# A change to a kernel

A Trainium2 kernel in Tile. Each change is traced through the code before it is run; then its result is given, and at the end why.

## The inputs

From the reference program:

~~~python
D_MODEL = 1024
BATCH = 1
SEQ = 256
DEPTH = 2
FOX_HEADS = 4
FOX_HEAD_DIM = 64
MOBA_HEADS = 4
MOBA_HEAD_DIM = 64
MOBA_BLOCK = 256
MOBA_TOPK = 3
MOBA_Q_CHUNK = 32
MLA_HEADS = 8
MLA_NOPE_DIM = 64
MLA_ROPE_DIM = 32
MLA_V_DIM = 64
MLA_Q_RANK = 256
MLA_KV_RANK = 128
ROPE_THETA = 10000.0
T5_BUCKETS = 32
T5_MAX_DISTANCE = 128
Q_BLOCK = 128
D_FF = -(-8 * D_MODEL // (3 * 256)) * 256
RMS_EPS = 1e-6
FOX_W = FOX_HEADS * FOX_HEAD_DIM
MOBA_W = MOBA_HEADS * MOBA_HEAD_DIM
MLA_W = MLA_HEADS * MLA_V_DIM
MIX_WIDTH = FOX_W + MOBA_W + MLA_W
IN_SIZES = (FOX_W, FOX_W, FOX_W, FOX_HEADS, MOBA_W, MOBA_W, MOBA_W, MLA_Q_RANK, MLA_KV_RANK, MLA_ROPE_DIM)
IN_WIDTH = 3 * FOX_W + FOX_HEADS + 3 * MOBA_W + MLA_Q_RANK + MLA_KV_RANK + MLA_ROPE_DIM
DEPTH_2 = 4
CHUNK = 64
N_MIXERS = 3
NORM_EPS = 1e-6
N_SUBLAYER_NORMS = 6
HG_EXPAND = 128
HG_HEADS = D_MODEL // HG_EXPAND
HG_F_DIM = HG_HEADS * HG_EXPAND
HG_V_DIM = D_MODEL // HG_HEADS
HG_BLOCK = 16
HG_MID = HG_BLOCK // 2
def setup_inputs(seed=0):
    out = dict(first_inputs(seed))
    for name, value in second_inputs(seed + 1).items():
        if name != "x":
            out[name + "_2"] = value
    return out
def setup_inputs(seed=0):
    import zlib
    import numpy as np
    out = dict(_drawn_inputs(seed))
    spreads = {}
    factors = {}
    for name, (base, spread) in spreads.items():
        noise = np.random.default_rng([zlib.crc32(name.encode()), seed]).standard_normal(out[name].shape)
        drawn = base * np.exp(spread * noise) if base else spread * noise
        out[name] = __import__('jax').numpy.asarray(drawn.astype(out[name].dtype))
    for name, factor in factors.items():
        out[name] = (out[name] * factor).astype(out[name].dtype)
    return out
~~~

## The kernel

This version passes the check below. Parts that the changes do not touch are left out, as marked.

~~~python
import math
from contextlib import ExitStack, contextmanager
import numpy as np
import concourse.bass as bass
import concourse.tile as tile
from concourse import mybir
F32 = mybir.dt.float32
F32R = mybir.dt.float32r
BF16 = mybir.dt.bfloat16
I32 = mybir.dt.int32
AF = mybir.ActivationFunctionType
OP = mybir.AluOpType
PSUM = bass.MemoryType.PSUM
P = 128
S = 256
D = 1024
DFF = 2816
KC = D // P
EPS = 1e-6
BIG = 1e30
UNIT = 2080
LAM_INIT = 0.8 - 0.6 * math.exp(-0.3 * 1)
PK = {}
_n = 0
for _k, _w in (("c", 8), ("b_ada", 64), ("g_pre", 32), ("lb_raw", 32), ("gnorm", 2), ("pool_scale", 8)):
    PK[_k] = _n
    _n += _w
PKW = _n
CO = {}
_n = 0
for _k, _w in (("ident", 128), ("tri", 384), ("causal", 256), ("cos", 32), ("sin", 32), ("flip", 128),
               ("dist", 256), ("chunk", 256), ("intra", 128), ("invc", 64)):
    CO[_k] = (_n, _n + _w)
    _n += _w
COW = _n
def shape_constants():
    c = np.zeros((P, COW), np.float32)
    def put(k, a):
        lo, hi = CO[k]
        c[:, lo:hi] = a
# ... lines 41 to 58 left out
def t5_onehot():
    n = 255 - np.arange(256)
    nf = np.maximum(n, 16).astype(np.float32)
    large = 16 + (np.log(nf / np.float32(16)) / np.float32(math.log(128 / 16)) * np.float32(16)).astype(np.int32)
    large = np.minimum(large, 31)
    b = np.where(n < 16, n, large)
    oh = np.zeros((32, 384), np.float32)
    oh[b, np.arange(256)] = 1.0
    return oh
def build(nc, tc, a, upto=99):
    es = ExitStack()
    with es:
        _build(nc, tc, a, es, upto)
def _build(nc, tc, a, es, upto):
    pool = lambda n, b, **k: es.enter_context(tc.tile_pool(name=n, bufs=b, **k))
    consts = pool("consts", 1)
    stage = pool("stage", 3)
# ... lines 76 to 78 left out
    wp = pool("wp", 2)
    rp = pool("rows", 3)
    small = pool("small", 3)
    pp = pool("pp", 2, space=PSUM)
    def bank(tag):
        return pp.tile([P, 512], F32, name=f"bank_{tag}", bufs=4 if tag == "c" else 2)
    pk = consts.tile([P, PKW], F32, name="pk")
    nc.sync.dma_start(pk, a["pk"])
    ident = consts.tile([P, P], F32, name="ident")
    mhalf = consts.tile([P, 1], F32, name="mhalf")
    nc.gpsimd.memset(mhalf, -0.5)
    ones = consts.tile([P, 1], F32, name="ones")
    nc.gpsimd.memset(ones, 1.0)
    onesq = consts.tile([P, P], F32, name="onesq")
    nc.gpsimd.memset(onesq, 1.0)
    def const(pl, first, last, name, later=None):
        lo, hi = CO[first][0], CO[last][1]
        t = pl.tile([P, hi - lo], F32, name=name)
        load = lambda: nc.sync.dma_start(t, a["cst"][:, lo:hi])
        load() if later is None else later.append(load)
        return lambda k: t[:, CO[k][0] - lo:CO[k][1] - lo]
    def pkc(key, j, n):
        o = PK[key] + j
        return pk[:, o:o + n]
    xt = [xp.tile([P, D], F32, name=f"x{t}") for t in range(2)]
    def load_x():
        nc.sync.dma_start(ident, a["cst"][:, CO["ident"][0]:CO["ident"][1]])
        for t in range(2):
            nc.sync.dma_start(xt[t], a["x"][t * P:(t + 1) * P, :])
    last_silu = [None]
    def silu(out, in_):
        last_silu[0] = nc.scalar.activation(out, in_, AF.Silu)
    def mm(out, lhsT, rhs, start=True, stop=True):
        return nc.tensor.matmul(out, lhsT, rhs, start=start, stop=stop)
    def mm3(out, ah, al, bh, bl, start, stop):
        mm(out, ah, bh, start, False)
        mm(out, ah, bl, False, False)
        return mm(out, al, bh, False, stop)
    def split(hi, lo, src, eng=nc.vector):
        return (nc.scalar.activation(hi, src, AF.Copy),
                eng.tensor_tensor(lo, src, hi.bitcast(F32), op=OP.subtract))
    background = []
    pace = [0.0, 0.0, 0]
    def step():
        background.pop(0)()
    converted = [None, None]
    def unit(*aps, eng=nc.vector):
# ... lines 126 to 128 left out
        w = stage.tile([P, UNIT], F32, name="wst")
        hi = hl.tile([P, UNIT], F32R, name="whi")
        lo = hl.tile([P, UNIT], F32R, name="wlo")
# ... lines 132 to 134 left out
        c = m * n // 2
        c = min(m * n, max(c, 1024)) if m * n > 1040 else m * n
        for s in (slice(0, c), slice(c, m * n)):
            if s.start < s.stop:
                converted[:] = split(hi[:, s], lo[:, s], w[:, s], eng)
        pace[2] -= 1
        if pace[2] < 0:
            pace[0] += pace[1]
        while pace[0] >= 1 and background:
            pace[0] -= 1
            step()
        return v[1], v[2]
    def kview(w, lo, hi):
        return w.rearrange("(k p) n -> p k n", p=P)[:, :, lo:hi]
    def bcast(ap, n, pl, name, tag=None):
        t = pl.tile([P, n], F32, name=name, tag=tag or name)
        nc.gpsimd.dma_start(t, bass.AP(tensor=ap.tensor, offset=ap.offset, ap=[[0, P], [1, n]]))
        return t
    def junk():
        return wp.tile([P, 512], BF16, name="junk")
    def rstd_of(v, eps):
        n = v.shape[1]
        s = small.tile([P, 1], F32, name="ss")
        if n == 2:
            nc.vector.tensor_scalar(s, v[:, 0:1], v[:, 1:2], eps, op0=OP.add, op1=OP.add)
        else:
            nc.vector.tensor_scalar(s, v, eps, None, op0=OP.add)
        r = small.tile([P, 1], F32, name="rr")
        nc.gpsimd.tensor_tensor(r, s, mhalf, op=OP.pow)
        return r
    def rstd(pieces, scale, eps=EPS):
        acc = small.tile([P, len(pieces)], F32, name=f"acc{len(pieces)}")
        for j, p in enumerate(pieces):
            w = p.shape[-1]
            nc.scalar.activation(junk()[:, :w], p, AF.Square, scale=scale, accum_out=acc[:, j:j + 1])
        return rstd_of(acc, eps)
    def new_h():
        h = hp.tile([P, KC, S], F32R, name="hh")
        l = hp.tile([P, KC, S], F32R, name="hlo")
        return h, l
    def normal(xx, r, hf, g=None):
        s = slice(hf * 512, hf * 512 + 512)
        xn = wp.tile([P, 512], F32, name="xn")
        if g is not None:
            nc.vector.scalar_tensor_tensor(xn, xx[:, s], r, g[:, s], op0=OP.mult, op1=OP.mult)
        else:
            nc.vector.tensor_scalar(xn, xx[:, s], r, None, op0=OP.mult)
        return xn
    def rows_rstd(xx):
        return rstd([xx[:, :512], xx[:, 512:]], 1 / 32)
    def prenorm(xx, t, g=None):
        r = rows_rstd(xx)
        return [normal(xx, r, hf, g) for hf in range(2)]
    def flip_half(xn, order=None):
        pt = bank("c").rearrange("p (k t) -> p k t", k=4)
        for k in range(4):
            behind(nc.tensor.transpose(pt[:, k, :], xn[:, k * P:k * P + P], ident), order)
        return pt
    def put_half(pt, hf, hh, hlo, t, A=None, sh=None, scalar=False, order=None):
# ... lines 194 to 198 left out
        z = wp.tile([P, 512], F32, name="z", tag="xn").rearrange("p (k t) -> p k t", k=4)
# ... lines 200 to 207 left out
    def turn(xns, hh, hlo, t, order, A=None, sh=None):
        for hf in range(2):
            put_half(flip_half(xns[hf], order), hf, hh, hlo, t, A, sh, hf == 1)
    def postnorm(ys, xx, g, half):
        r = rstd(ys, (2 if half else 1) / 32, (4 if half else 1) * EPS)
        for hf in range(2):
            s = slice(hf * 512, hf * 512 + 512)
            z = wp.tile([P, 512], F32, name="xn")
            nc.vector.tensor_tensor(z, ys[hf], g[:, s], op=OP.mult)
            nc.vector.scalar_tensor_tensor(xx[:, s], z, r, xx[:, s], op0=OP.mult, op1=OP.add)
    def new_y(tags):
        return [[bank(tags[t]) for _ in range(2)] for t in range(2)], set()
    def add(ys, t, hs, ah, al, dh, dl, last=False):
        ts = slice(t * P, t * P + P)
        for c in range(2):
            for h in hs:
                s = slice(h * 512, h * 512 + 512)
                inst = mm3(ys[0][t][h], ah[:, c, ts], al[:, c, ts], dh[:, c, s], dl[:, c, s],
                    (t, h) not in ys[1], last and c == 1)
                ys[1].add((t, h))
        return inst
    def finish_y(ys, items, mid):
        for it in items[:-1]:
            add(ys, 0, (0, 1), *it)
        for h in range(2):
            add(ys, 0, (h,), *items[-1], last=True)
        for i, it in enumerate(items[:-1]):
            last = add(ys, 1, (0, 1), *it)
            if i == MID:
                mid(ys[0], last)
        for h in range(2):
            add(ys, 1, (h,), *items[-1], last=True)
        return ys[0]
    def rows2(w, j):
        return w[j * 256:(j + 1) * 256, :].rearrange("(c p) n -> p c n", p=P)
    latest = [None]
    def proj_fm(u, h, tag="a"):
        ps = bank(tag).rearrange("p (c t) -> p c t", c=2)
        for c in range(2):
            cs = slice(c * P, c * P + P)
            for k in range(KC):
                latest[0] = mm3(ps[:, c, :], u[0][:, k, cs], u[1][:, k, cs], h[0][:, k, :], h[1][:, k, :],
                    k == 0, k == KC - 1)
        return ps
    def proj_tm(us, h, t, ps, k=0):
        ts = slice(t * P, t * P + P)
        for u in us:
            for i in range(u[0].shape[1]):
                latest[0] = mm3(ps, h[0][:, k, ts], h[1][:, k, ts], u[0][:, i, :], u[1][:, i, :], k == 0, k == KC - 1)
                k += 1
        return ps
    def transposed(src, nch, dst_h, dst_l, c0, t, order=None):
        pt = bank("c")
        for k in range(nch):
            behind(nc.tensor.transpose(pt[:, k * P:k * P + P], src[:, k * P:k * P + P], ident), order)
        o = slice(t * P, t * P + P)
        split(dst_h[:, c0:c0 + nch, o], dst_l[:, c0:c0 + nch, o],
              pt[:, :nch * P].rearrange("p (k t) -> p k t", t=P))
    NF = DFF // 256
    HEAD, TAIL, MID = 2, 4, 2
    def swiglu(gu, dn, h, late, mid):
        with tc.tile_pool(name="ffn", bufs=2) as fp:
            def act():
                return (fp.tile([P, 2, S], F32R, name="ah", bufs=4), fp.tile([P, 2, S], F32R, name="al", bufs=4))
            def gate_up(i):
                return [unit(kview(gu, o + i * 256, o + i * 256 + 256)) for o in (0, DFF)]
# ... lines 274 to 277 left out
            def turns():
                while todo:
                    transposed(*todo.pop(0), order=latest[0])
            for t in range(2):
                for i in range(HEAD):
# ... lines 283 to 291 left out
                    s = fp.tile([P, 256], F32, name="st")
# ... lines 293 to 298 left out
            for i in range(HEAD, NF):
# ... lines 300 to 303 left out
                s = fp.tile([P, 2, S], F32, name="silu")
# ... lines 305 to 317 left out
    def softmax_scores(s, nb, scale, pl, out=None):
        p = out if out is not None else pl.tile([P, 384], F32, name="p")
        mn = small.tile([P, 2], F32, name="mn")
        sm = small.tile([P, 2], F32, name="sm")
        for t, (c, b) in enumerate(((slice(0, 128), slice(128, 256)), (slice(128, 384), slice(0, 256)))):
            nc.vector.tensor_tensor_reduce(p[:, c], s[:, c], nb[:, b], scale=-scale, scalar=3e38,
                                           op0=OP.add, op1=OP.min, accum_out=mn[:, t:t + 1])
        for t, c in enumerate((slice(0, 128), slice(128, 384))):
            expo(p[:, c], p[:, c], scale=-1.0, bias=mn[:, t:t + 1], accum_out=sm[:, t:t + 1])
        return p, sm
    def scores(qT, kT, extra=None):
        s = bank("b")
        mm(s[:, 0:128], qT[:, 0:128], kT[:, 0:128], True, extra is None)
        if extra:
            mm(s[:, 0:128], extra[0][:, 0:128], extra[1][:, 0:128], False, True)
        mm(s[:, 128:384], qT[:, 128:256], kT, True, extra is None)
        if extra:
            mm(s[:, 128:384], extra[0][:, 128:256], extra[1], False, True)
        return s
    def weighted(p, V, dv, pl, copy):
        pt = bank("c")
        for j in range(3):
            nc.tensor.transpose(pt[:, j * P:j * P + P], p[:, j * P:j * P + P], ident)
        pT = pl.tile([P, 384], F32, name="pT")
        copy(pT, pt[:, :384])
        o = bank("c")[:, :2 * dv].rearrange("p (t v) -> p t v", t=2)
        mm(o[:, 0, :], pT[:, 0:128], V(0))
        mm(o[:, 1, :], pT[:, 128:256], V(0), True, False)
        mm(o[:, 1, :], pT[:, 256:384], V(1), False, True)
        return o
    def project_out(wo, oT, order, mid):
        ys = new_y("ab")
        return finish_y(ys, [(oT[0][:, 2 * j:2 * j + 2, :], oT[1][:, 2 * j:2 * j + 2, :], *unit(rows2(wo, j)))
                             for j in order], mid)
    guard = [None]
    def behind(inst, earlier):
        if earlier is not None:
            tc.add_manual_dep(inst.ins, earlier.ins.name,
                              mybir.DependencyInfo(mybir.DependencyClass.NoSync, mybir.DependencyReason.DATA),
                              reason="order")
        return inst
    def expo(out, in_, **k):
        behind(nc.scalar.activation(out, in_, AF.Exp, **k), guard[0])
    def logn(out, in_, **k):
        behind(nc.scalar.activation(out, in_, AF.Ln, **k), guard[0])
    def log_exp_set():
        guard[0] = behind(nc.scalar.preload_act_table_set("natural_log_exp_and_others"), last_silu[0])
    def first_block(nxt):
        with ExitStack() as bs:
            bp = bs.enter_context(tc.tile_pool(name="blk1", bufs=1))
            sc = bp.tile([P, KC], F32, name="sc")
            silu(sc, pkc("c", 0, KC))
            grow = {}
            def ada_parts(l, j, hf, fin):
                acc = [None]
                def part(q):
                    def go():
                        if q == 0:
                            acc[0] = bp.tile([P, 512], F32, name="ada", bufs=2)
                        w = stage.tile([P, UNIT], F32, name="wst")
                        v = w[:, :2048].rearrange("p (k n) -> p k n", k=4)
                        c = j * D + hf * 512
                        nc.sync.dma_start(v, kview(a["w_ada"][l], c, c + 512)[:, 4 * q:4 * q + 4, :])
                        for i in range(4):
                            k = 4 * q + i
                            if k == 0:
                                nc.vector.tensor_scalar(acc[0], v[:, i, :], sc[:, k:k + 1], None, op0=OP.mult)
                            else:
                                nc.vector.scalar_tensor_tensor(acc[0], v[:, i, :], sc[:, k:k + 1], acc[0],
                                                               op0=OP.mult, op1=OP.add)
                        if q == 1:
                            fin(acc[0], hf)
                    return go
                return [part(q) for q in range(2)]
            free = ["c"]
            cols = {}
            def col(l, j, scale):
                out = []
                def fin(acc, hf):
                    if hf == 0:
                        out.append(bp.tile([P, KC], F32, name=f"col{j}_{l}"))
                    ps = bank(free[0])
                    for k in range(4):
                        mm(ps[:, k:k + 1], acc[:, k * P:k * P + P], ones[:, 0:1])
                    o = out[0][:, hf * 4:hf * 4 + 4]
                    i = {0: 0, 1: 1, 3: 2, 4: 3}[j]
                    nc.vector.tensor_tensor(o, ps[:, :4], pkc("b_ada", (l * 4 + i) * 8 + hf * 4, 4), op=OP.add)
                    if scale:
                        g = pkc("g_pre", (l * 2 + (j == 4)) * 8 + hf * 4, 4)
                        nc.vector.scalar_tensor_tensor(o, o, 1.0, g, op0=OP.add, op1=OP.mult)
                    if hf == 1:
                        cols[l, j] = out[0]
                return ada_parts(l, j, 0, fin) + ada_parts(l, j, 1, fin)
            def row(l, j, g):
                out = []
                def fin(acc, hf):
                    if hf == 0:
                        out.append(rp.tile([P, D], F32, name="row"))
                    s = slice(hf * 512, hf * 512 + 512)
                    bt = bcast(a["b_ada"][l, j * D + hf * 512:j * D + hf * 512 + 512], 512, wp, "xn")
                    gt = bcast(g[s], 512, wp, "xn")
                    ps = bank(free[0])
                    mm(ps, onesq, acc)
                    o = out[0][:, s]
                    nc.vector.tensor_tensor(o, ps, bt, op=OP.add)
                    nc.vector.tensor_tensor(o, o, gt, op=OP.mult)
                    if hf == 1:
                        grow[l, j] = out[0]
                return ada_parts(l, j, 0, fin) + ada_parts(l, j, 1, fin)
            def t5_diagonals():
                oh = wp.tile([32, 384], F32, name="oh", tag="xn")
                nc.sync.dma_start(oh, a["onehot"])
                tab = bp.tile([32, 4], F32, name="tab")
                nc.sync.dma_start(tab, a["t5_table"])
                ps = bank("a")
                mm(ps[:4, :384], tab, oh)
                bv = wp.tile([4, 384], F32, name="bv", tag="xn")
                nc.vector.tensor_scalar(bv, ps[:4, :384], 8.0, None, op0=OP.mult)
                nc.gpsimd.dma_start(a["scratch"], bv)
            def t5_bias():
                scr = a["scratch"]
                t5 = bp.tile([P, 4, S], F32, name="t5")
                flip = const(bp, "flip", "flip", "flip")("flip")
                for h2 in range(2):
                    fl = wp.tile([P, 2, S], F32, name="fl", tag="xn")
                    nc.sync.dma_start(fl, bass.AP(tensor=scr.tensor, offset=scr.offset + h2 * 768,
                                                  ap=[[1, P], [384, 2], [1, S]]))
                    ps = bank("a")
                    mm(ps, flip, fl.rearrange("p h k -> p (h k)"))
                    for h in range(2):
                        nc.vector.tensor_tensor(t5[:, h2 * 2 + h, :], ps[:, h * S:h * S + S], cst("causal"), op=OP.add)
                return t5
            load_x()
            t5_diagonals()
            h = new_h()
            for j in range(2):
                cols[0, j] = bp.tile([P, KC], F32, name=f"col{j}_0")
            def modulation(hf, tag):
                ps = bank(tag)
                for j in range(2):
                    acc = bp.tile([P, 512], F32, name="ada", bufs=2)
                    for q in range(2):
                        w = stage.tile([P, UNIT], F32, name="wst")
# ... lines 461 to 474 left out
            def modulated(hf, ps, order):
                for j in range(2):
                    o = cols[0, j][:, hf * 4:hf * 4 + 4]
                    behind(nc.vector.tensor_tensor(o, ps[:, 4 * j:4 * j + 4], pkc("b_ada", j * 8 + hf * 4, 4), op=OP.add),
                           order)
                o = cols[0, 1][:, hf * 4:hf * 4 + 4]
                nc.vector.scalar_tensor_tensor(o, o, 1.0, pkc("g_pre", hf * 4, 4), op0=OP.add, op1=OP.mult)
            rs = [rows_rstd(xt[t]) for t in range(2)]
            pts = []
            for hf in range(2):
                pts.append([])
                for t in range(2):
                    xn = wp.tile([P, 512], F32, name="xn")
# ... lines 488 to 492 left out
            def start(kh, on_scalar, on_vector):
                ps, order = sums.pop()
                modulated(kh, ps, order if kh else on_vector)
                for t in range(2):
                    put_half(pts[kh][t], kh, *h, t, cols[0, 1], cols[0, 0], t == 1, on_scalar)
                if kh == 0:
                    loads[0]()
                    sums.append(modulation(1, "c"))
            t5 = []
            background.extend(row(0, 2, a["g_mix_post"][0]) + col(0, 3, False) + col(0, 4, True))
            def have(d, k):
                while k not in d:
                    step()
                return d[k]
            def mixer(l):
                def body(h, late, mid):
                    pace[1:] = (1.4, 0.5)[l], 4
                    free[0] = "c"
                    if l == 1:
                        background.extend(col(1, 4, True))
                    return hybrid(l, h, late, mid, cst, t5, t5_bias)
                return (None, lambda t: prenorm(xt[t], t),
                        lambda xns, h, t, order: turn(xns, *h, t, order, A=have(cols, (l, 1)), sh=cols[l, 0]), body,
                        lambda ys, t: postnorm(ys[t], xt[t], have(grow, (l, 2)), False))
            def ffn(l):
                def body(h, late, mid):
                    pace[1:] = 0.7, 4
                    free[0] = "b"
                    background.extend(row(l, 5, a["g_ffn_post"][l]))
                    if l == 0:
                        background.extend(col(1, 0, False) + col(1, 1, True) + row(1, 2, a["g_mix_post"][1])
                                          + col(1, 3, False))
                    return swiglu(a["w_gate_up"][l], a["w_down"][l], h, late, mid)
                return (None, lambda t: prenorm(xt[t], t),
                        lambda xns, h, t, order: turn(xns, *h, t, order, A=have(cols, (l, 4)), sh=cols[l, 3]), body,
                        lambda ys, t: postnorm(ys[t], xt[t], have(grow, (l, 5)), False))
            subs = [mixer(0), ffn(0), mixer(1), ffn(1)]
            return run(subs[:upto], nxt, (h, start))
    def hybrid(l, h, late, mid, cst, t5, t5_bias):
        w = a["w_in"][l]
        log_exp_set()
        causal = cst("causal")
        tri = cst("tri")
        cos, sin = (cst(k).rearrange("p (t d) -> p t d", t=2) for k in ("cos", "sin"))
        with ExitStack() as ms:
            mp = ms.enter_context(tc.tile_pool(name="mix1", bufs=1))
            ap = ms.enter_context(tc.tile_pool(name="att1", bufs=2))
            def rope(dst, src, t, n, pl):
                sv = src.rearrange("p n (u d) -> p n u d", u=2)
                dv = dst.rearrange("p n (u d) -> p n u d", u=2)
                c4 = cos[:, t:t + 1, :].unsqueeze(1).to_broadcast([P, n, 2, 16])
                s4 = sin[:, t:t + 1, :].unsqueeze(1).to_broadcast([P, n, 2, 16])
                ta = pl.tile([P, n, 2, 16], F32, name=f"ra{n}", bufs=1)
                tb = pl.tile([P, n, 2, 16], F32, name=f"rb{n}", bufs=1)
                nc.vector.tensor_tensor(ta, sv, c4, op=OP.mult)
                nc.vector.tensor_tensor(tb, sv, s4, op=OP.mult)
                nc.vector.tensor_tensor(dv[:, :, 0, :], ta[:, :, 0, :], tb[:, :, 1, :], op=OP.subtract)
                nc.vector.tensor_tensor(dv[:, :, 1, :], ta[:, :, 1, :], tb[:, :, 0, :], op=OP.add)
            def w_half(kh, eng, *cs):
                return unit(*[kview(w, c, c + n)[:, 4 * kh:4 * kh + 4, :] for c, n in cs], eng=eng)
            def latents_w(kh, eng=nc.vector):
                return w_half(kh, eng, (1540, 416), (768, 4))
            def values_w(kh, eng=nc.vector):
                return w_half(kh, eng, (512, 256), (1284, 256))
            cqT = [mp.tile([P, 2, S], F32R, name=f"cqT{i}") for i in range(2)]
            ckT = [mp.tile([P, 1, S], F32R, name=f"ckT{i}") for i in range(2)]
            kr = mp.tile([P, 2, 32], F32, name="kr")
            vf = mp.tile([P, 2, S], F32, name="va")
            vm = mp.tile([P, 2, S], F32, name="vb")
            lf = mp.tile([P, 2, 4], F32, name="lf")
# ... lines 563 to 565 left out
            def half(u, kh, t, ps):
                proj_tm([u], h, t, ps, 4 * kh)
            def latents(t):
                if not gains:
                    gl = wp.tile([P, 388], F32, name="gl", tag="xn")
                    gains.extend((gl[:, 0:256], gl[:, 256:384], gl[:, 384:388]))
                    for dst, src in zip(gains, (a["g_q_lat"][l], a["g_kv_lat"][l], a["b_forget"][l])):
                        nc.sync.dma_start(dst, bass.AP(tensor=src.tensor, offset=src.offset,
                                                       ap=[[0, P], [1, src.shape[0]]]))
                gq, gkv, bf = gains
                ps = pl[t]
                lat = ap.tile([P, 384], F32, name="lat", tag="p")
                rq = rstd([ps[:, 0:256]], 1 / 16)
                rk = rstd([ps[:, 256:384]], 128 ** -0.5)
                nc.vector.scalar_tensor_tensor(lat[:, 0:256], ps[:, 0:256], rq, gq, op0=OP.mult, op1=OP.mult)
                nc.vector.scalar_tensor_tensor(lat[:, 256:384], ps[:, 256:384], rk, gkv, op0=OP.mult, op1=OP.mult)
                rope(kr[:, t:t + 1, :], ps[:, 384:416].unsqueeze(1), t, 1, ap)
                nc.vector.tensor_tensor(lf[:, t, :], ps[:, 416:420], bf, op=OP.add)
                return lat
            def turn_latents(lat, t):
                transposed(lat[:, 0:256], 2, cqT[0], cqT[1], 0, t, latest[0])
                transposed(lat[:, 256:384], 1, ckT[0], ckT[1], 0, t, latest[0])
            def values(t):
                nc.scalar.activation(vf[:, t, :], pv[t][:, 0:256], AF.Copy)
                nc.scalar.activation(vm[:, t, :], pv[t][:, 256:512], AF.Copy)
            def banks(t):
                pl[t] = bank("ab"[t])[:, :420]
                pv[t] = bank("ab"[t])
            if l == 0:
                lats = []
                for kh in range(2):
                    ul = latents_w(kh, nc.gpsimd if kh else nc.vector)
                    order = list(converted)
                    uv = values_w(kh, nc.gpsimd)
# ... lines 600 to 611 left out
            else:
                uls, uvs = [latents_w(kh) for kh in range(2)], [values_w(kh) for kh in range(2)]
                lat = None
                for t in range(2):
# ... lines 616 to 623 left out
                    lat = latents(t)
                    half(uvs[1], 1, t, pv[t])
                    values(t)
                turn_latents(lat, 1)
            o_tok = [mp.tile([P, D], F32, name=f"o{t}") for t in range(2)]
            oT = new_h()
            def qk(c0, nm):
                ps = proj_fm(unit(kview(w, c0, c0 + 256)), h)
                t = mp.tile([P, 2, S], F32, name=nm)
                nc.scalar.activation(t, ps, AF.Copy)
                return t
            qf = qk(0, "qa")
            kf = qk(256, "ka")
            if not t5:
                t5.append(t5_bias())
            na = mp.tile([P, 2, 4], F32, name="na")
            nc.vector.scalar_tensor_tensor(na, lf, -1.0, lf, op0=OP.mult, op1=OP.min)
            expo(na, na)
            logn(na, na, bias=1.0)
            nc.vector.scalar_tensor_tensor(lf, lf, 0.0, na, op0=OP.min, op1=OP.subtract)
            ext = wp.tile([P, 2, 2, P], F32, name="ext", tag="xn")
# ... lines 645 to 649 left out
            fc = mp.tile([P, 2], F32, name="fc")
            nc.sync.dma_start(fc, a["foxc"])
            fox = [mp.tile([P, S], F32, name=f"fox{i}") for i in range(2)]
            for i in range(2):
# ... lines 654 to 659 left out
            def mla_half(hf):
                qT = mp.tile([96, 4, S], F32, name="qTm")
                kT = mp.tile([96, 4, S], F32, name="kTm")
                Vm = mp.tile([P, 2, 4, 64], F32, name="Vm")
                for t in range(2):
                    ts = slice(t * P, t * P + P)
                    ps = bank("a")
                    for k in range(2):
                        c = slice(hf * 384, hf * 384 + 384)
                        mm3(ps[:, :384], cqT[0][:, k, ts], cqT[1][:, k, ts], uq[0][:, k, c], uq[1][:, k, c],
                            k == 0, k == 1)
                    pv = ps[:, :384].rearrange("p (h d) -> p h d", h=4)
                    qt = ap.tile([P, 4, 96], F32, name="qt", tag="p")
                    nc.scalar.activation(qt[:, :, 0:64], pv[:, :, 0:64], AF.Copy)
                    rope(qt[:, :, 64:96], pv[:, :, 64:96], t, 4, ap)
                    ps = bank("a")
                    c = slice(hf * 512, hf * 512 + 512)
                    mm3(ps, ckT[0][:, 0, ts], ckT[1][:, 0, ts], ukv[0][:, 0, c], ukv[1][:, 0, c], True, True)
                    pv = ps.rearrange("p (h d) -> p h d", h=4)
                    kt = ap.tile([P, 4, 96], F32, name="kt", tag="pT")
                    nc.scalar.activation(kt[:, :, 0:64], pv[:, :, 0:64], AF.Copy)
                    nc.scalar.activation(Vm[:, t, :, :], pv[:, :, 64:128], AF.Copy)
                    nc.vector.tensor_copy(kt[:, :, 64:96], kr[:, t:t + 1, :].to_broadcast([P, 4, 32]))
                    for src, dst in ((qt, qT), (kt, kT)):
                        pt = bank("c")
                        for j in range(4):
                            nc.tensor.transpose(pt[:96, j * P:j * P + P], src[:, j, :], ident)
                        nc.vector.tensor_copy(dst[:, :, ts], pt[:96, :].rearrange("p (h t) -> p h t", h=4))
                return qT, kT, Vm
            def attend(qT, kT, nb, scale, V, c0, extra=None):
                s = scores(qT, kT, extra)
                p, sm = softmax_scores(s, nb, scale, ap)
                rs = small.tile([P, 2], F32, name="rs")
                nc.vector.reciprocal(rs, sm)
                o = weighted(p, V, 64, ap, nc.scalar.copy)
                for t in range(2):
                    nc.scalar.activation(o_tok[t][:, c0:c0 + 64], o[:, t, :], AF.Copy, scale=rs[:, t:t + 1])
            def group_norm(c0, n):
                gg = bcast(a["g_group"][l, c0:c0 + n], n, wp, "gg", tag="xn")
                for t in range(2):
                    s = slice(c0, c0 + n)
                    r = rstd([o_tok[t][:, s]], n ** -0.5)
                    nc.vector.scalar_tensor_tensor(o_tok[t][:, s], o_tok[t][:, s], r, gg[:, :n], op0=OP.mult, op1=OP.mult)
                    transposed(o_tok[t][:, s], n // P, *oT, c0 // P, t)
            def mla(hf, qT, kT, Vm):
                for j in range(4):
                    attend(qT[:, j, :], kT[:, j, :], causal, 96 ** -0.5, lambda t, j=j: Vm[:, t, j, :],
                           512 + (hf * 4 + j) * 64)
            def heads64(q, k, v, c0, bias, extra):
                for j in range(4):
                    b = slice((j % 2) * 64, (j % 2) * 64 + 64)
                    attend(q[b, j // 2, :], k[b, j // 2, :], bias(j), 0.125, lambda t, j=j: v[:, t, j * 64:j * 64 + 64],
                           c0 + j * 64, extra(j))
# ... lines 713 to 723 left out
    def lower_bounds():
        lr = pk[:, PK["lb_raw"]:PK["lb_raw"] + 32].rearrange("p (l k) -> p l k", l=4)
        mx = consts.tile([P, 8], F32, name="lmx")
# ... lines 727 to 729 left out
        le = consts.tile([P, 4, 8], F32, name="le")
        nc.vector.tensor_tensor(le, lr, mx.unsqueeze(1).to_broadcast([P, 4, 8]), op=OP.subtract)
        nc.scalar.activation(le, le, AF.Exp)
        ls = consts.tile([P, 8], F32, name="lsum")
# ... lines 734 to 737 left out
        nc.vector.tensor_tensor(le, le, ls.unsqueeze(1).to_broadcast([P, 4, 8]), op=OP.mult)
        res = {}
        cum = consts.tile([P, 8], F32, name="lcum")
        nc.vector.tensor_copy(cum, le[:, 0, :])
        for l in range(4):
            if l:
                nc.vector.tensor_tensor(cum, cum, le[:, l, :], op=OP.add)
            if l % 3 == 0:
                lb = consts.tile([P, 8], F32, name=f"lb{l}")
                nc.vector.tensor_tensor(lb, cum, le[:, 0, :], op=OP.subtract)
                lb1 = consts.tile([P, 8], F32, name=f"lc{l}")
# ... lines 749 to 752 left out
    def hgrn(h, late, mid, j, layer, w, wo):
        with ExitStack() as ms:
            mp = ms.enter_context(tc.tile_pool(name="hgrn", bufs=1))
            mp2 = ms.enter_context(tc.tile_pool(name="hgrn2", bufs=2))
            intra = const(mp, "intra", "intra", "intra")("intra").bitcast(I32).unsqueeze(1).to_broadcast([P, 2, P])
            zr = mp.tile([P, 384], BF16, name="zr")
            nc.gpsimd.memset(zr, 0.0)
            first = mp.tile([P, 64, 8], F32, name="first")
            last = mp.tile([P, 64, 8], F32, name="last")
# ... lines 762 to 766 left out
            def flat(t):
                return t.rearrange("p c t -> p (c t)")
            def features(p):
                pf = proj_fm(unit(kview(w, D + p * 256, D + p * 256 + 256)), h)
                f = mp.tile([P, 513], F32, name="f")
# ... lines 772 to 778 left out
                k = mp.tile([P, 512], F32, name="k")
                nc.scalar.activation(k, f[:, 0:512], AF.Copy, scale=-1.0, bias=1.0)
                X = mp.tile([P, 512], F32, name="X")
                Y = mp.tile([P, 512], F32, name="Y")
# ... lines 783 to 788 left out
                q = mp.tile([P, 512], F32, name="q")
                nc.scalar.activation(q, flat(pq), AF.Copy)
                def halves(t, l):
                    v = t.rearrange("p (n u l) -> p n u l", u=2, l=l)
                    return v[:, :, 0, :], v[:, :, 1, :]
# ... lines 794 to 797 left out
                qr = mp2.tile([P, 512], F32, name="qr")
                kr = mp2.tile([P, 512], F32, name="kr")
# ... lines 800 to 803 left out
                for l in (8, 16, 32, 64, 128):
                    n = 256 // l
                    (x0, x1), (y0, y1), (q0, q1), (k0, k1) = (halves(z, l) for z in (X, Y, q, k))
                    if l > 8:
                        ql = mp2.tile([P, n, l], F32, name=f"q{l}")
                        kl = mp2.tile([P, n, l], F32, name=f"k{l}")
# ... lines 810 to 817 left out
            def values_gates(ps, late=None):
                us, res = {}, {}
                for t in range(2):
                    for p in ps:
                        if t == 0:
                            us[p] = [unit(kview(w, o * D + p * 256, o * D + p * 256 + 256)) for o in (2, 3)]
                            res[p] = (mp2.tile([P, 2, 256], F32, name="v"), mp2.tile([P, 2, 256], F32, name="g"))
# ... lines 825 to 834 left out
            def core(fs, v):
                qr, kr, qs, ks = fs
                po = bank("c").rearrange("p (t c v) -> p t c v", t=2, c=2)
                for c in range(2):
# ... lines 839 to 855 left out
                    A = mp2.tile([P, 3, P], F32, name="A")
# ... lines 857 to 865 left out
            def finish(p, po, g):
                acc = small.tile([P, 4], F32, name="acc4")
# ... lines 868 to 872 left out
                r = small.tile([P, 4], F32, name="rr4")
# ... lines 874 to 885 left out
            def heads(p, fs, vg):
                finish(p, core(fs, vg[0]), vg[1])
# ... lines 888 to 899 left out
    def diff(h, late, mid, w, lam, subln, wo):
        with ExitStack() as ms:
            mp = ms.enter_context(tc.tile_pool(name="diff", bufs=1))
            mp2 = ms.enter_context(tc.tile_pool(name="diff2", bufs=2))
# ... lines 904 to 908 left out
            lp = mp.tile([P, 2, 64], F32, name="lp")
            nc.vector.tensor_tensor(lp, lt[:, 0:4:2, :], lt[:, 1:4:2, :], op=OP.mult)
            ld = mp.tile([P, 2], F32, name="ld")
            nc.vector.reduce_sum(ld, lp, axis=mybir.AxisListType.X)
            expo(ld, ld)
            nlam = mp.tile([P, 1], F32, name="nlam")
            nc.vector.tensor_scalar(nlam, ld[:, 1:2], ld[:, 0:1], -LAM_INIT, op0=OP.subtract, op1=OP.add)
            us = [unit(kview(w, 2 * D + p * 256, 2 * D + p * 256 + 256)) for p in range(4)]
            vs = [mp.tile([P, 2, 256], F32, name=f"v{p}") for p in range(4)]
# ... lines 918 to 922 left out
            def pair(p):
                q = mp2.tile([P, 2, S], F32, name="q")
                nc.scalar.activation(q, proj_fm(unit(kview(w, p * 256, p * 256 + 256)), h), AF.Copy)
                k = mp2.tile([P, 2, S], F32, name="k")
                nc.scalar.activation(k, proj_fm(unit(kview(w, D + p * 256, D + p * 256 + 256)), h), AF.Copy)
                return q, k, vs[p]
            oT = new_h()
            def attention(p, q, k, v):
                ot = [mp2.tile([P, 256], F32, name=f"ot{t}") for t in range(2)]
                for c in range(2):
                    hd = 2 * p + c
                    nb = mp2.tile([P, S], F32, name="nb")
                    nc.vector.scalar_tensor_tensor(nb, dist, -8.0 * 2.0 ** -(hd + 1), chunk, op0=OP.mult, op1=OP.add)
                    pg = []
                    for g in range(2):
                        b = slice(g * 64, g * 64 + 64)
                        s = scores(q[b, c, :], k[b, c, :])
                        e = mp2.tile([P, 384], F32, name=f"e{g}")
                        pg.append(softmax_scores(s, nb, 0.125, mp2, e))
                    (e0, s0), (e1, s1) = pg
                    r0 = small.tile([P, 2], F32, name="r0")
                    r1 = small.tile([P, 2], F32, name="r1")
# ... lines 945 to 965 left out
    def pooling(h, late, mid, w, wg, wo):
        with ExitStack() as ms:
            mp = ms.enter_context(tc.tile_pool(name="pool", bufs=1))
            mp2 = ms.enter_context(tc.tile_pool(name="pool2", bufs=2))
            ic = const(mp, "invc", "invc", "ic")("invc")
            base = [mp.tile([P, 2, 16 + S], F32, name=f"u{g}") for g in range(4)]
            sums = [mp.tile([P, 2, 16 + S], F32, name=f"sum{i}") for i in range(2)]
# ... lines 973 to 975 left out
            for t in range(2):
                for g in (3, 2, 1):
                    if t == 0:
                        us[g] = unit(kview(w, g * 256, g * 256 + 256))
                    ut = mp2.tile([P, 256], F32, name="ut")
# ... lines 981 to 991 left out
            for g in (3, 2, 1, 0):
# ... lines 993 to 1000 left out
                pt = mp2.tile([P, 2, S], F32, name="p")
                nc.vector.scalar_tensor_tensor(pt, src[:, :, 16:], 1.0 / win, u, op0=OP.mult, op1=OP.subtract)
                fx = mp2.tile([P, 2, 16], F32, name="fx")
# ... lines 1004 to 1006 left out
                ph = mp2.tile([P, 2, S], F32R, name="ph")
                pl = mp2.tile([P, 2, S], F32R, name="pl")
# ... lines 1009 to 1024 left out
        def sublayer(l, n, mixer, half):
            rows = {}
            def setup():
                for k in range(2):
                    rows[k] = bcast(a["gains"][l, 2 * n + k], D, rp, "row")
            def body(h, late, mid):
                return mixer(h, late, mid)
            subs.append((setup, lambda t: prenorm(xt[t], t, g=rows[0]),
                         lambda xns, h, t, order: turn(xns, *h, t, order), body,
                         lambda ys, t: postnorm(ys[t], xt[t], rows[1], half)))
# ... lines 1035 to 1047 left out
        def begin(sub, h, t):
            _, pre, put, _, _ = sub
            xns = pre(t)
            return lambda order: put(xns, h, t, order)
# ... lines 1052 to 1057 left out
            def mid(ys, order):
                post(ys, 0)
                if after:
                    n.extend(new_h())
                    begin(after, n, 0)(order)
# ... lines 1063 to 1075 left out
_RENAMED = {
# ... lines 1077 to 1080 left out
_SAME = ("t5_table", "w_ada", "b_ada", "g_mix_post", "w_in", "b_forget", "g_q_lat", "w_uq", "g_kv_lat", "w_ukv",
# ... lines 1082 to 1087 left out
    def columns(v):
        return v.reshape(-1, KC, P).transpose(2, 0, 1).reshape(P, -1)
# ... lines 1090 to 1102 left out
def kernel(**inputs):
# ... lines 1104 to 1107 left out
    for name, v in layout(inputs).items():
        arrays[f"in_{name}_dram"] = v
        aps[name] = nc.dram_tensor(f"in_{name}_dram", v.shape, mybir.dt.from_np(v.dtype), kind="ExternalInput").ap()
    aps["out"] = nc.dram_tensor("out_0_dram", (S, D), F32, kind="ExternalOutput").ap()
    aps["scratch"] = nc.dram_tensor("scratch_dram", (4, 384), F32, kind="Internal").ap()
# ... lines 1113 to 1117 left out
~~~

## The check

Each version is built for the chip and then run in the instruction-level simulator with its race detector on. The run must end, and the outputs must be finite and agree with the reference within bounds. A version can fail by a data race, a semaphore race, a deadlock, NaN or inf, wrong values, a read of memory that it has not written, or a refusal by the build. The simulator fills memory that was never written with NaN and refuses most reads of bytes that still belong to an earlier tile. Tile gives a tile its slot at its first write; tiles of one tag take their slots in the order in which the code first writes them, while other ready work may be reordered; a deadlock over slots is found when the kernel is built.

## Change 1, to the kernel above

~~~diff
--- before.py
+++ after.py
@@ -18,7 +18,7 @@
 KC = D // P
 EPS = 1e-6
 BIG = 1e30
-UNIT = 2080
+UNIT = 2048
 LAM_INIT = 0.8 - 0.6 * math.exp(-0.3 * 1)
 PK = {}
 _n = 0
@@ -147,11 +147,11 @@
     def kview(w, lo, hi):
         return w.rearrange("(k p) n -> p k n", p=P)[:, :, lo:hi]
     def bcast(ap, n, pl, name, tag=None):
-        t = pl.tile([P, n], F32, name=name, tag=tag or name)
+        t = pl.tile([P, n], F32, name=name, tag=tag or name, bufs=2 if name == "bg" else None)
         nc.gpsimd.dma_start(t, bass.AP(tensor=ap.tensor, offset=ap.offset, ap=[[0, P], [1, n]]))
         return t
     def junk():
-        return wp.tile([P, 512], BF16, name="junk")
+        return wp.tile([P, 512], BF16, name="junk", bufs=1)
     def rstd_of(v, eps):
         n = v.shape[1]
         s = small.tile([P, 1], F32, name="ss")
@@ -368,7 +368,7 @@
             sc = bp.tile([P, KC], F32, name="sc")
             silu(sc, pkc("c", 0, KC))
             grow = {}
-            def ada_parts(l, j, hf, fin):
+            def ada_parts(l, j, hf, fin, early=None):
                 acc = [None]
                 def part(q):
                     def go():
@@ -385,10 +385,10 @@
                             else:
                                 nc.vector.scalar_tensor_tensor(acc[0], v[:, i, :], sc[:, k:k + 1], acc[0],
                                                                op0=OP.mult, op1=OP.add)
-                        if q == 1:
-                            fin(acc[0], hf)
+                        if q == 1 and early:
+                            early(hf)
                     return go
-                return [part(q) for q in range(2)]
+                return [part(q) for q in range(2)] + [lambda: fin(acc[0], hf)]
             free = ["c"]
             cols = {}
             def col(l, j, scale):
@@ -398,7 +398,7 @@
                         out.append(bp.tile([P, KC], F32, name=f"col{j}_{l}"))
                     ps = bank(free[0])
                     for k in range(4):
-                        mm(ps[:, k:k + 1], acc[:, k * P:k * P + P], ones[:, 0:1])
+                        behind(mm(ps[:, k:k + 1], acc[:, k * P:k * P + P], ones[:, 0:1]), latest[0])
                     o = out[0][:, hf * 4:hf * 4 + 4]
                     i = {0: 0, 1: 1, 3: 2, 4: 3}[j]
                     nc.vector.tensor_tensor(o, ps[:, :4], pkc("b_ada", (l * 4 + i) * 8 + hf * 4, 4), op=OP.add)
@@ -410,20 +410,22 @@
                 return ada_parts(l, j, 0, fin) + ada_parts(l, j, 1, fin)
             def row(l, j, g):
                 out = []
+                bg = []
+                def early(hf):
+                    for src in (a["b_ada"][l, j * D + hf * 512:j * D + hf * 512 + 512], g[hf * 512:hf * 512 + 512]):
+                        bg.append(bcast(src, 512, bp, "bg"))
                 def fin(acc, hf):
                     if hf == 0:
                         out.append(rp.tile([P, D], F32, name="row"))
                     s = slice(hf * 512, hf * 512 + 512)
-                    bt = bcast(a["b_ada"][l, j * D + hf * 512:j * D + hf * 512 + 512], 512, wp, "xn")
-                    gt = bcast(g[s], 512, wp, "xn")
                     ps = bank(free[0])
-                    mm(ps, onesq, acc)
+                    behind(mm(ps, onesq, acc), latest[0])
                     o = out[0][:, s]
-                    nc.vector.tensor_tensor(o, ps, bt, op=OP.add)
-                    nc.vector.tensor_tensor(o, o, gt, op=OP.mult)
+                    nc.vector.tensor_tensor(o, ps, bg.pop(0), op=OP.add)
+                    nc.vector.tensor_tensor(o, o, bg.pop(0), op=OP.mult)
                     if hf == 1:
                         grow[l, j] = out[0]
-                return ada_parts(l, j, 0, fin) + ada_parts(l, j, 1, fin)
+                return ada_parts(l, j, 0, fin, early) + ada_parts(l, j, 1, fin, early)
             def t5_diagonals():
                 oh = wp.tile([32, 384], F32, name="oh", tag="xn")
                 nc.sync.dma_start(oh, a["onehot"])
@@ -434,10 +436,11 @@
                 bv = wp.tile([4, 384], F32, name="bv", tag="xn")
                 nc.vector.tensor_scalar(bv, ps[:4, :384], 8.0, None, op0=OP.mult)
                 nc.gpsimd.dma_start(a["scratch"], bv)
-            def t5_bias():
+            def t5_bias(mp):
                 scr = a["scratch"]
                 t5 = bp.tile([P, 4, S], F32, name="t5")
-                flip = const(bp, "flip", "flip", "flip")("flip")
+                flip = mp.tile([P, P], F32, name="flip", tag="kb")
+                nc.sync.dma_start(flip, a["cst"][:, CO["flip"][0]:CO["flip"][1]])
                 for h2 in range(2):
                     fl = wp.tile([P, 2, S], F32, name="fl", tag="xn")
                     nc.sync.dma_start(fl, bass.AP(tensor=scr.tensor, offset=scr.offset + h2 * 768,
@@ -506,7 +509,7 @@
                 return d[k]
             def mixer(l):
                 def body(h, late, mid):
-                    pace[1:] = (1.4, 0.5)[l], 4
+                    pace[1:] = (2.2, 0.7)[l], 5
                     free[0] = "c"
                     if l == 1:
                         background.extend(col(1, 4, True))
@@ -516,7 +519,7 @@
                         lambda ys, t: postnorm(ys[t], xt[t], have(grow, (l, 2)), False))
             def ffn(l):
                 def body(h, late, mid):
-                    pace[1:] = 0.7, 4
+                    pace[1:] = 1.1, 6
                     free[0] = "b"
                     background.extend(row(l, 5, a["g_ffn_post"][l]))
                     if l == 0:
@@ -537,13 +540,13 @@
         with ExitStack() as ms:
             mp = ms.enter_context(tc.tile_pool(name="mix1", bufs=1))
             ap = ms.enter_context(tc.tile_pool(name="att1", bufs=2))
-            def rope(dst, src, t, n, pl):
+            def rope(dst, src, t, n):
                 sv = src.rearrange("p n (u d) -> p n u d", u=2)
                 dv = dst.rearrange("p n (u d) -> p n u d", u=2)
                 c4 = cos[:, t:t + 1, :].unsqueeze(1).to_broadcast([P, n, 2, 16])
                 s4 = sin[:, t:t + 1, :].unsqueeze(1).to_broadcast([P, n, 2, 16])
-                ta = pl.tile([P, n, 2, 16], F32, name=f"ra{n}", bufs=1)
-                tb = pl.tile([P, n, 2, 16], F32, name=f"rb{n}", bufs=1)
+                r = wp.tile([P, 2, n, 2, 16], F32, name="rope", tag="xn")
+                ta, tb = r[:, 0], r[:, 1]
                 nc.vector.tensor_tensor(ta, sv, c4, op=OP.mult)
                 nc.vector.tensor_tensor(tb, sv, s4, op=OP.mult)
                 nc.vector.tensor_tensor(dv[:, :, 0, :], ta[:, :, 0, :], tb[:, :, 1, :], op=OP.subtract)
@@ -579,8 +582,8 @@
                 rk = rstd([ps[:, 256:384]], 128 ** -0.5)
                 nc.vector.scalar_tensor_tensor(lat[:, 0:256], ps[:, 0:256], rq, gq, op0=OP.mult, op1=OP.mult)
                 nc.vector.scalar_tensor_tensor(lat[:, 256:384], ps[:, 256:384], rk, gkv, op0=OP.mult, op1=OP.mult)
-                rope(kr[:, t:t + 1, :], ps[:, 384:416].unsqueeze(1), t, 1, ap)
                 nc.vector.tensor_tensor(lf[:, t, :], ps[:, 416:420], bf, op=OP.add)
+                rope(kr[:, t:t + 1, :], ps[:, 384:416].unsqueeze(1), t, 1)
                 return lat
             def turn_latents(lat, t):
                 transposed(lat[:, 0:256], 2, cqT[0], cqT[1], 0, t, latest[0])
@@ -635,7 +638,7 @@
             qf = qk(0, "qa")
             kf = qk(256, "ka")
             if not t5:
-                t5.append(t5_bias())
+                t5.append(t5_bias(mp))
             na = mp.tile([P, 2, 4], F32, name="na")
             nc.vector.scalar_tensor_tensor(na, lf, -1.0, lf, op0=OP.mult, op1=OP.min)
             expo(na, na)
@@ -671,7 +674,7 @@
                     pv = ps[:, :384].rearrange("p (h d) -> p h d", h=4)
                     qt = ap.tile([P, 4, 96], F32, name="qt", tag="p")
                     nc.scalar.activation(qt[:, :, 0:64], pv[:, :, 0:64], AF.Copy)
-                    rope(qt[:, :, 64:96], pv[:, :, 64:96], t, 4, ap)
+                    rope(qt[:, :, 64:96], pv[:, :, 64:96], t, 4)
                     ps = bank("a")
                     c = slice(hf * 512, hf * 512 + 512)
                     mm3(ps, ckT[0][:, 0, ts], ckT[1][:, 0, ts], ukv[0][:, 0, c], ukv[1][:, 0, c], True, True)
~~~

### Trace

1. The diff, hunk by hunk.
 a. `UNIT` 2080 to 2048: widths of `wst`, `whi`, `wlo`.
 b. `bcast` gets `bufs=2` for name "bg", otherwise `None`; `junk` goes to one slot.
 c. `ada_parts` makes three closures per half, with `fin` separate and `early` after the second part.
 d. `col`: its four matmuls go `behind(..., latest[0])`.
 e. `row`: broadcasts move from `wp` tag "xn" to `bp` tag "bg", issued by `early`; its matmul also goes behind `latest[0]`.
 f. `t5_bias(mp)`: `flip` becomes an `mp` tile of tag "kb".
 g. `pace`: 2.2/0.7 after 5 units in the mixers, 1.1 after 6 in the feed-forward.
 h. `rope`: `ra`/`rb` become one "xn" tile; the `lf` add moves before `rope`; both callers and the `t5_bias` call change.

2. UNIT. Among the printed requests are: `latents_w` 4*(416+4) = 1680; `values_w` 4*(256+256) = 2048; `gate_up` and `qk` 8*256 = 2048; `rows2` 2*1024 = 2048; the ada slice `w[:, :2048]`. For `uq` the slices show 2 chunks of 768, 1536 in all; `ukv` is 1024 wide with one chunk. None passes 2048. The `unit` calls of `pooling` for `wg` and parts of `unit` are left out.

3. `bcast`. The "bg" tile is [P, 512], 2 KiB per slot, two slots. Other printed callers ("row", "gg") pass `bufs=None`. Does that keep the pool's count? `None` is the natural value for an omitted argument, and nothing printed contradicts it. A small residue of doubt stays about the builder.

4. `junk` with one slot. Every use is the main output of a Square activation on ScalarE, and no line reads it; only `accum_out` is read. Successive tiles wait for a release by the same engine's earlier write. No consumer can see overwritten bytes.

5. The closures. For one `row` the background holds part0, part1+early, fin, part0', part1'+early, fin': 6 entries. `acc` is a list per `ada_parts` call, so the lambda reads `acc[0]` when run, after part0 filled it. `background.pop(0)` keeps the order. Between part0 and fin no other background "ada" tile begins, so two slots suffice.
 `early(0)` appends the b_ada half, then the g half; `fin(…, 0)` pops b_ada for the add and g for the multiply. `early(1)` appends two more, popped by `fin(…, 1)`. The slices `g[hf*512:hf*512+512]` equal the old `g[s]`. The list never exceeds two tiles, so it matches the two slots. The third tile's DMA waits for the reads of `fin(0)`, which are traced earlier: no wait points forward.

6. `behind(mm(...), latest[0])`. `mm` returns the instruction, and `latest[0]` is `None` (handled) or a TensorE instruction traced earlier. Could the edge close a cycle? Each new edge points back in trace order, and the operands `acc`, `ones`, `onesq` have writers traced earlier. The data dependency on `acc` remains tracked, so NoSync removes nothing.

7. PSUM banks for `fin`. In the mixer `free[0]` is "c" with four slots. At the start of layer 0, four `pts` banks are planned, and `start(0)` adds `modulation(1, "c")`. Might a background `fin` want a bank there? The four units `latents_w`, `values_w`, twice, take `pace[2]` from 5 to 1, so no step occurs; the old 4 ended at 0 with none either. In the feed-forward `pace[0]` now first grows at the seventh unit instead of the fifth, while HEAD's 2*2 units come first. The output bank tags of `swiglu` are left out.

8. Does the work finish before it is wanted? Mixer 0 queues row, col, col = 18 steps. Its units are about 4 + 2 + 2 + 2 + 4 = 14, giving 9*2.2 = 19.8. Feed-forward 0 queues 5*6 = 30 and has 22 + 11 = 33 units, 27*1.1 = 29.7, to which the 19.8 - 18 = 1.8 left in `pace[0]` by mixer 0 is added, so no step remains. Mixer 1 adds 6, with 9*0.7 = 6.3. Were a step left, `have(cols, (1, 4))` would step inside `begin`, after `pre(t)` holds both "xn" slots. A `row` fin there would formerly have wanted "xn"; now only `col` steps could remain, needing `wst`, `ada` and a "c" bank, and `have` is evaluated before the flips. `cols[1, 0]` precedes `cols[1, 1]` in the queue, and `cols[l, 3]` precedes `cols[l, 4]`, so the direct lookups find their keys.

9. `flip` in tag "kb". `mp` has one slot per tag. `flip` is written by its DMA after `qa` and `ka`, read by the two matmuls of `t5_bias`, and not used later. The other user would be a `qk(..., "kb")` in left-out lines; the printed names "qa", "ka", "va", "vb" suggest it comes afterwards. If so it waits for those matmuls. If no such tag exists, `flip` simply has its own slot. `t5` itself is still in `bp`, so it outlives `mp` for layer 1. The DMA source columns are CO["flip"], 128 wide, as before.

10. `rope`. The tile is [P, 2, n, 2, 16]: for n = 4, 256 floats, 1 KiB, inside the 2 KiB slot. `r[:, 0]` and `r[:, 1]` have the shape [P, n, 2, 16] of `sv` and `c4`. Both halves are written before the subtract and add read them. The multiplies take one PSUM input and one SBUF input; the Trainium skill's PSUM page allows VectorE one tensor input from PSUM, so this is legal.

11. Slots of "xn" (two). `gl` is held from latents(0) to the last read of its `bf` part in latents(1). At latents(0): `gl` in one slot, rope's tile in the other, released by its two final ops. At latents(1): the `lf` add now precedes `rope`, so `gl` can be gone. Could the late tile's `xns` hold both slots in layer 1? Their release needs only the transposes, which depend on already written tiles and on matmuls from before; afterwards the `z` tiles are transient and pass through one slot. Lines 616 to 623 are left out, but no printed holder keeps a second slot across `rope`. In `mla_half`, `ext` and `fl` were consumed earlier, leaving slots free. The allocation comes from a free pool, so a held `gl` does not block the other slot.

12. Space per partition in the mixer: +4096 for "bg"; -1024 junk; -384 stage; -512 flip; -1280 for `ra1`, `rb1`, `ra4`, `rb4`; net +896, less 256 per `hl` slot (count left out). Two `hl` slots give +384, four give -128. In the feed-forward the growth is about 2.1 KiB less 256 per `hl` slot, with `mix1` and `att1` closed. The total cannot be formed, as several pools are left out.

13. Weighing. No data race, unwritten read or value change follows from any printed line. The riskiest new access is rope's tile in tag "xn" beside the long-lived `gl`; it closes because only one slot is held, and the `lf` add before `rope` frees that one at the second tile. Remaining doubts are space, `bufs=None` and the hidden bank tags of `swiglu`. The forecast is that this version passes.

Verdict before the run: it passes the check (chance of passing: 80 in 100).

### Result

The version passed the check.

## Why change 1 passed

A near version deadlocked:

~~~text
DeadlockException: Deadlock detected!
Tile flip_663 (needed by I-664, InstDMACopy from kernel.py::443) is waiting for a slot of tag 'bg' of pool 'blk1' (bufs=2); all of that tag's slots are held by bg_607, bg_609.
Tile ext_682 (needed by I-683, InstMemset from kernel.py::648) is waiting for a slot of tag 'xn' of pool 'wp' (bufs=2); all of that tag's slots are held by fl_665, fl_671.
Tile bank_b_792 (needed by I-793, InstMatmult from kernel.py::112) is waiting for a slot of tag 'bank_b' (without tag= or offset=, a tile's tag is its name) of pool 'pp' (bufs=2); all of that tag's slots are held by bank_b_740, bank_b_766.
[cut]
~~~

From that version to this one:

~~~diff
--- before.py
+++ after.py
@@ -437,8 +437,8 @@
                 nc.vector.tensor_scalar(bv, ps[:4, :384], 8.0, None, op0=OP.mult)
                 nc.gpsimd.dma_start(a["scratch"], bv)
-            def t5_bias():
+            def t5_bias(mp):
                 scr = a["scratch"]
                 t5 = bp.tile([P, 4, S], F32, name="t5")
-                flip = bp.tile([P, P], F32, name="flip", tag="bg", bufs=2)
+                flip = mp.tile([P, P], F32, name="flip", tag="kb")
                 nc.sync.dma_start(flip, a["cst"][:, CO["flip"][0]:CO["flip"][1]])
                 for h2 in range(2):
@@ -639,5 +639,5 @@
             kf = qk(256, "ka")
             if not t5:
-                t5.append(t5_bias())
+                t5.append(t5_bias(mp))
             na = mp.tile([P, 2, 4], F32, name="na")
             nc.vector.scalar_tensor_tensor(na, lf, -1.0, lf, op0=OP.mult, op1=OP.min)
~~~

The place most easily broken is the home of `flip`, now that the background broadcasts own the two-slot tag "bg". `early(hf)` writes two "bg" tiles as soon as a `row` half's second part has run. They are released only by the reads in `fin`, which is now a separate background entry that runs at a later `step()`. A call of `t5_bias` can fall between the two.

The near version put `flip` in that tag: `tag="bg", bufs=2`. Its message says that `flip_663` waits for a slot of 'bg', both held by `bg_607` and `bg_609`. Their readers, `bg.pop(0)` twice in `fin`, come later in the code. The matmuls of `t5_bias` need `flip`, so `fl_665` and `fl_671` keep both "xn" slots and `ext_682` waits as well. How the chain closes is not said in the printed lines of the message; likely the late `fin` stands behind work that these waits hold up.

The passing version writes `flip = mp.tile([P, P], F32, name="flip", tag="kb")`. No pending broadcast holds that tag. The deciding rule, that a tile waits until a slot of its own tag is released, comes from the message.

On a chip. No chip run of this version is shown, and a pass in the simulator leaves that open.

The trace in hindsight. The forecast was right. Step 9 examined the deciding line, but left the tag's other user to left-out lines and did not ask what "bg" would have done. Step 5 says the third tile's wait points at reads "traced earlier", which is true among the broadcasts; `flip` in that tag would have broken it.

Step 8's queue counts hold: `row`, `col`, `col` at 6 entries each make 18, and the five jobs of the first feed-forward make 30; its unit counts rest partly on left-out lines. Steps 7, 11 and 12 also lean on left-out lines. The pass settles the doubts on `bufs=None`, space and hidden bank tags.

To carry over. When a background job's broadcasts are issued in one step and read in a later one, check that no tile needed between the two steps shares their tag, since their slots stay held until the later step runs.
